# A change to a kernel

A Trainium2 kernel in raw Bass. Each change is traced through the code before it is run; then its result is given, and at the end why.

## The inputs

From the reference program:

~~~python
D_MODEL = 2048
BATCH = 1
SEQ = 256
DEPTH = 2
CHUNK = 64
N_META = 16
N_MIXERS = 2
N_MLA = (DEPTH + N_MIXERS - 1) // N_MIXERS
N_LRU = DEPTH // N_MIXERS
MLA_HEADS = 16
Q_LORA = 512
KV_LORA = 512
QK_NOPE = 128
QK_ROPE = 64
V_HEAD = 128
ROPE_THETA = 10000.0
Q_BLOCK = 128
D_RNN = D_MODEL
RNN_BLOCKS = 16
RNN_BW = D_RNN // RNN_BLOCKS
CONV_W = 4
LRU_C = 8.0
D_FF = -(-8 * D_MODEL // (3 * 256)) * 256
RMS_EPS = 1e-6
NEG_BIG = -1e30
HEAD_DIM = 64
HALF_DIM = HEAD_DIM // 2
N_MIXERS_2 = 4
N_HEADS_PER_MIXER = 8
MIX_WIDTH = N_MIXERS_2 * N_HEADS_PER_MIXER * HEAD_DIM
IN_COLS = 4 * MIX_WIDTH + N_HEADS_PER_MIXER
N_QK_NORMED = 3
DILATED_SEGMENTS = ((128, 1), (512, 4), (2048, 16))
MOBA_BLOCK = 256
MOBA_TOPK = 3
MOBA_Q_CHUNK = 64
NEG = -1e30
SCALE = HEAD_DIM ** -0.5
_drawn_inputs = setup_inputs
def setup_inputs(seed=0):
    out = dict(first_inputs(seed))
    for name, value in second_inputs(seed + 1).items():
        if name != "x":
            out[name + "_2"] = value
    return out
def setup_inputs(seed=0):
    import zlib
    import numpy as np
    out = dict(_drawn_inputs(seed))
    spreads = {}
    factors = {'norm_mix': 4.079,
     'mla_q_norm': 8.0,
     'mla_kv_norm': 8.0,
     'lru_b_gate_a': 8.0,
     'lru_b_gate_x': 8.0,
     'norm_gain_2': 4.891,
     'q_norm_gain_2': 8.0,
     'k_norm_gain_2': 8.0}
    for name, (base, spread) in spreads.items():
        noise = np.random.default_rng([zlib.crc32(name.encode()), seed]).standard_normal(out[name].shape)
        drawn = base * np.exp(spread * noise) if base else spread * noise
        out[name] = __import__('jax').numpy.asarray(drawn.astype(out[name].dtype))
    for name, factor in factors.items():
        out[name] = (out[name] * factor).astype(out[name].dtype)
    return out
~~~

## The kernel

This version passes the check below. Parts that the changes do not touch are left out, as marked.

~~~python
from contextlib import ExitStack
import concourse.bass as bass
import numpy as np
from concourse import mybir
F32 = mybir.dt.float32
F32R = mybir.dt.float32r
ALU = mybir.AluOpType
ACT = mybir.ActivationFunctionType
X = mybir.AxisListType.X
P = 128
D = 2048
KD = D // P
META = 16
SEQ = 256
# ... lines 15 to 24 left out
QK = NOPE + ROPE
VH = 128
# ... lines 27 to 32 left out
HD = 64
MIX = 2048
SCALE2 = HD ** -0.5
# ... lines 36 to 39 left out
UQ = 2 * QK
# ... lines 41 to 60 left out
def constant_tables():
    at, n = table_columns()
    out = np.zeros((P, n), np.float32)
    p = np.arange(P)
    def put(name, value):
        out[:, at[name][0]:at[name][1]] = value
    put("ident", np.eye(P))
    put("ones", 1.0)
    put("pairs", p[:, None] // HD == p[None, :] // HD)
    put("swap", p[:, None] == (p[None, :] // HD) * HD + (p[None, :] % HD + HD // 2) % HD)
    inv = np.float32(1.0) / (np.float32(10000.0) ** (np.arange(0, HD, 2, dtype=np.float32) / np.float32(HD)))
    ang = np.arange(T, dtype=np.float32)[:, None] * inv[None, :].astype(np.float32)
    row = p % HD % (HD // 2)
    sign = np.where(p % HD < HD // 2, -1.0, 1.0)
    put("cos", np.cos(ang).T[row])
    put("sin", np.sin(ang).T[row] * sign[:, None])
    chunk = np.where(np.arange(T) < META, 0, 1 + (np.arange(T) - META) // CHUNK)
    masks = np.zeros((P, MS), np.float32)
    for q0, at_key, keys in QT:
        masks[:, at_key:at_key + keys] = np.where(chunk[None, :keys] <= chunk[np.minimum(q0 + p, T - 1)][:, None], 0.0, NEG)
    put("mla_mask", masks)
    def two_tiles(f):
        return np.concatenate([f(p[:, None], p[None, :]), f(P + p[:, None], np.arange(2 * P)[None, :])], 1)
    def dilated(q, k):
        d = q - k
        count = ((d >= 0) & (d <= 128)) * 1 + ((d >= 0) & (d % 4 == 0)) + ((d >= 0) & (d % 16 == 0))
        return np.where(count > 0, np.log(np.maximum(count, 1)), NEG)
    put("dil_mask", two_tiles(dilated))
    put("causal", two_tiles(lambda q, k: np.where(k <= q, 0.0, NEG)))
    k = p[:, None]
    put("stick", np.concatenate([k < np.arange(2 * P)[None, :], k < p[None, :]], 1))
    put("after", p[:, None] > p[None, :])
# ... lines 93 to 99 stand in the diff
    with ExitStack() as ctx:
        sems = {}
        def sem(name):
            sems[name] = ctx.enter_context(nc.semaphore(name))
            return sems[name]
        def sb(name, shape, dt=F32, stack=ctx):
            return stack.enter_context(nc.sbuf_tensor(name, shape, dt))
# ... lines 107 to 110 left out
        w_hi = sb("w_hi", [P, 2, SLOT], F32R)
        w_lo = sb("w_lo", [P, 2, SLOT], F32R)
        tab = sb("tab", [P, NT])
# ... lines 114 to 118 left out
        xn = sb("xn", [P, 4, T])
        with ExitStack() as s:
# ... lines 121 to 131 left out
            kn = sb("kn", [P, 2, T], F32, s)
# ... lines 133 to 144 left out
        with ExitStack() as s:
# ... lines 146 to 152 left out
            la = sb("la", [P, 4, T], F32, s)
            lb = sb("lb", [P, 4, T], F32, s)
# ... lines 155 to 163 stand in the diff
            t2 = sb("t2", [P, 4, SEQ], F32, s)
            head_hl = sb("head_hl", [P, 2, 4, SEQ], F32R, s)
# ... lines 166 to 171 left out
            lf = sb("lf", [P, 3, 16], F32, s)
            lf_wide = sb("lf_wide", [P, 2, P], F32, s)
            cum_hi = sb("cum_hi", [P, SEQ], F32R, s)
            cum_lo = sb("cum_lo", [P, SEQ], F32R, s)
# ... lines 176 to 179 left out
            r_tok = sb("r_tok", [P, 2, 8], F32, s)
            cq = xn[:, 2, SEQ:SEQ + 16].rearrange("p (a b) -> p a b", a=2)
        ps = ctx.enter_context(nc.psum_tensor("ps", [P, 8, 512], F32))
        def tb(name, rows=slice(0, P)):
            a, b = TC[name]
            return tab[rows, a:b]
        def vc(name, i=0, n=1):
            if isinstance(i, int):
                return vec[:, VC[name] + i:VC[name] + i + n]
            return vec[:, bass.ds(VC[name] + i, n)]
        landed = [sem(f"landed{i}") for i in range(RAW)]
        first_in = sem("first_in")
        hi_half = sem("hi_half")
        lo_half = sem("lo_half")
        slot_half = sem("slot_half")
# ... lines 195 to 199 left out
        slot_done = sem("slot_done")
        pair_free = [sem("pair0_free"), sem("pair1_free")]
        tables_in = sem("tables_in")
# ... lines 203 to 209 stand in the diff
        acc_folded = sem("acc_folded")
        ln_made = sem("ln_made")
# ... lines 212 to 264 left out
        root_made = sem("root_made")
# ... lines 266 to 276 stand in the diff
        wide_cleared = sem("wide_cleared")
        rows_made = sem("rows_made")
        rows_rounded = sem("rows_rounded")
        sel_made = sem("sel_made")
        cq_summed = sem("cq_summed")
        cq_made = sem("cq_made")
# ... lines 283 to 288 left out
        r_tok_made = sem("r_tok_made")
# ... lines 290 to 320 left out
        def after(place, turns, slots=4, blocks=1):
            return Place(place.n + turns * slots, place.p[0] + turns * blocks, place.p[1] + turns * blocks)
# ... lines 323 to 325 left out
        FT = FH // 256
        FFN = [after(WO, 4), None]
# ... lines 328 to 331 left out
        B2 = after(FFN[1], 2 * (FT + 4))
        UNITS = 8
        LT = 2 * UNITS + 4
# ... lines 335 to 365 left out
        def cols(w, k0, kn, col, n=256):
            v = w.rearrange("(k p) n -> p k n", p=P)[:, k0:k0 + kn, :]
            return v[:, :, col:col + n] if isinstance(col, int) else v[:, :, bass.ds(col, n)]
# ... lines 369 to 374 stand in the diff
            if n == HEAD.n - 1:
# ... lines 376 to 385 left out
            nope, rope = slice(0, 2 * NOPE), slice(2 * NOPE, UQ)
            return [(heads[:, :, :, 0:NOPE], joint(hi, nope), joint(lo, nope)),
                    (heads[:, :, :, NOPE:QK], joint(hi, rope), joint(lo, rope))]
        def chunk_at(t, c):
            return t[:, c, :] if isinstance(c, int) else t[:, bass.ds(c, 1), :].rearrange("p o t -> p (o t)")
# ... lines 391 to 398 stand in the diff
            def load(n, rn, src, kn, width, first=False):
                if not first:
                    sp.wait_ge(lo_made, n - RAW + 1 + 4 * rn)
                sp.dma_start(slot_view(raw, n % RAW, kn, width), src).then_inc(landed[n % RAW], 16)
# ... lines 403 to 406 left out
            def tokens_in(i):
                sp.dma_start(h[:, 4 * i:4 * i + 4, :], xv[:, 4 * i:4 * i + 4, :]).then_inc(x_in[i], 16)
            tokens_in(0)
            sp.dma_start(vec[:], vecs).then_inc(vecs_in, 16)
            sp.dma_start(slot_view(raw, 0, 8, 256)[:, 0:4, :], cols(mla_w_in, 0, 4, 0)).then_inc(first_in, 16)
            sp.dma_start(slot_view(raw, 0, 8, 256)[:, 4:8, :], cols(mla_w_in, 4, 4, 0)).then_inc(landed[0], 16)
# ... lines 413 to 418 left out
            sp.dma_start(tab[:], tables).then_inc(tables_in, 16)
# ... lines 420 to 465 left out
            with sp.Fori(0, 4) as r:
# ... lines 467 to 470 left out
                for x in range(2):
                    load(LRU.n + 6 + x, LRT * r,
                         lru_y_gates[:, bass.ds(2 * r + x, 1), :], 1, WG)
            for half in range(2):
                for i in range(4):
                    load(LWO.n + 4 * half + i, 0, cols(lru_w_o, 8 * half, 8, 256 * i), 8, 256)
# ... lines 477 to 487 stand in the diff
                sp.wait_ge(y2_made, before(u, ROTATED) + 1 + PER_LAYER[ROTATED] * layer)
                for a in range(4):
                    sp.dma_start(t2[32 * a:32 * a + 32, :, :],
# ... lines 491 to 499 stand in the diff
                        unit_slots(layer, u, part)
                with sp.Fori(0, 4) as r:
                    for i in range(4):
                        k0 = KD * layer + 8 * (i // 2)
                        load(B2.n + 8 * UNITS + i, r + LT * layer,
# ... lines 505 to 507 left out
            for r in range(4):
                for x in range(2):
                    sp.wait_ge(pair_free[x], end.p[x] - 3 + r)
                    two = slice(4 * r + 2 * x, 4 * r + 2 * x + 2)
                    sp.dma_start(out_k[:, two, :], h[:, two, META:T]).then_inc(out_done, 16)
            sp.wait_ge(out_done, 8 * 16)
        @block.tensor
        def _(pe):
            def use_slot(n, rn, kn, width, k0, a_hi, a_lo, outs, first, last, moving_weights=False, at_chunk=None,
                         more=None, ahead=None):
                hi, lo = slot_view(w_hi, n % 2, kn, width), slot_view(w_lo, n % 2, kn, width)
                half = 4 if kn == 11 else kn // 2
                for k in range(kn):
                    if k == 0:
                        pe.wait_ge(lo_half, n + 1 + 4 * rn)
                    if k == half:
                        mm.then_inc(slot_half, 1)
                        pe.wait_ge(lo_made, n + 1 + 4 * rn)
                    if at_chunk is not None:
                        at_chunk(k0 + k)
                    x_of = (a_hi[:, k0 + k, :], a_lo[:, k0 + k, :])
                    if ahead is not None and k0 + k < 4:
                        x_of = (ahead[:, 0, k, :], ahead[:, 1, k, :])
                    for out, c in outs:
                        for i, (w, x) in enumerate(((hi, x_of[0]), (hi, x_of[1]), (lo, x_of[0]))):
                            l, r = (x[:, c], w[:, k, :]) if moving_weights else (w[:, k, c], x)
                            mm = pe.matmul(out, l, r, start=first and k == 0 and i == 0,
                                           stop=last and k == kn - 1 and i == 2)
                if more:
                    mm = more()
                mm.then_inc(slot_done, 1)
            def bank(b, n=T, rows=slice(0, P)):
                return ps[rows, b, 0:n]
            def pair_wait(x, count):
# ... lines 542 to 555 stand in the diff
            def turns(place, count, kn, a_hi, a_lo, tokens, at_chunk=None, behind=None, add=0):
                turn(place, add, add, kn, a_hi, a_lo, tokens, at_chunk, behind)
                with pe.Fori(1, count) as r:
                    turn(place, r + add, r + add, kn, a_hi, a_lo, tokens)
            def sum_squares(nm, blocks, tokens, b=4, of=acc):
# ... lines 561 to 565 left out
                pe.matmul(bank(b, tokens), ones[:], of[:, 0, 0:tokens], start=blocks > 2, stop=True).then_inc(ss_made, 1)
# ... lines 567 to 582 left out
            def three_passes(out, w, a, at, rows, first, last):
                for k in rows:
                    for i, (wt, x) in enumerate(((w[0], a[0]), (w[0], a[1]), (w[1], a[0]))):
                        mm = pe.matmul(out, wt[:, k, at:at + P], x[:, k, :], start=first and k == rows[0] and i == 0,
# ... lines 587 to 625 left out
            def turn_values(hs, r):
                if not isinstance(r, int) or hs > 0:
                    pe.wait_ge(mpt_out, hs + 2 * r)
                for x in range(2):
                    pe.wait_ge(vt_out, 2 * hs + x + 1 + 4 * r)
                    for tt in range(3):
                        tn = min(P, T - P * tt)
                        mm = pe.transpose(ps[0:tn, 2 + x, VH * tt:VH * tt + VH], vT[:, x, P * tt:P * tt + tn], tb("ident"))
# ... lines 634 to 720 left out
            def lru_turn(r, at_chunk=None):
                turn(LRU, LRT * r, LRT * r, 8, xh, xl, T, at_chunk,
                     {1: lambda: sum_squares(N_MIX1, 8, T)} if at_chunk else None)
                def gates(x):
# ... lines 725 to 727 left out
                    for c in range(2):
                        pe.wait_ge(xc_ready, 2 * x + c + 1 + 4 * r)
                        for g in range(2):
                            at = slice(W8 + P * (2 * c + g), W8 + P * (2 * c + g + 1))
                            hi, lo = w_hi[:, n % 2, at], w_lo[:, n % 2, at]
                            for i, (w, a) in enumerate(((hi, xc_hi), (hi, xc_lo), (lo, xc_hi))):
                                mm = pe.matmul(bank(4 + 2 * c + g), w, a[:, 2 * x + c, :], start=i == 0, stop=i == 2)
# ... lines 735 to 737 left out
                turn(after(LRU, 1), LRT * r, LRT * r, 8, x_hi[:, :, META:T], x_lo[:, :, META:T], SEQ,
                     more={2: lambda: gates(0), 3: lambda: gates(1)})
# ... lines 740 to 761 left out
            xh2, xl2 = x_hi[:, :, 0:SEQ], x_lo[:, :, 0:SEQ]
            for layer in range(2):
                def scores2(u):
                    m, is_normed, _ = unit_kind(u)
                    if is_normed:
                        pe.wait_ge(qk_made, before(u, NORMED) + 1 + PER_LAYER[NORMED] * layer)
# ... lines 768 to 773 stand in the diff
                        rows = slice(64 * (hd % 2), 64 * (hd % 2) + 64)
                        q, k = qk[rows, hd // 2, :], qk[rows, 2 + hd // 2, :]
                        if m == 1:
                            pe.matmul(ps[:, 4 + hd, 0:256], k[:, 0:P], q, start=True, stop=True)
                            mm = pe.matmul(ps[:, 4 + hd, 256:384], k[:, P:256], q[:, P:256], start=True, stop=True)
# ... lines 779 to 782 left out
                        mm = pe.matmul(low, q[:, 0:P], k[:, 0:P], start=True, stop=not forget)
# ... lines 784 to 786 left out
                        mm = pe.matmul(high, q[:, P:256], k, start=True, stop=not forget)
                        if forget:
                            pe.matmul(high, select, cum_hi[rows, :], start=False, stop=False)
                            mm = pe.matmul(high, select, cum_lo[rows, :], start=False, stop=True)
                    mm.then_inc(s_made, 1)
                def turn_probs2(u):
                    if unit_kind(u)[0] == 1:
                        pe.wait_ge(sp_made, before(u, STICK) + 1 + 2 * layer)
                        for hd in range(4):
# ... lines 796 to 798 left out
                            mm = pe.matmul(ps[:, 4 + hd, 256:384], tb("after"), w[:, 256:384], start=True, stop=True)
                        mm.then_inc(after_made, 1)
                    else:
                        pe.wait_ge(p_made, 2 * (before(u, NORMED) + 1 + PER_LAYER[NORMED] * layer))
                        for hd in range(4):
                            for a in (0, 128, 256):
                                mm = pe.transpose(ps[:, 4 + hd, a:a + P], s2[:, hd, a:a + P], tb("ident"))
                        mm.then_inc(pt_made, 1)
                def values2(u):
                    pe.wait_ge(pt_ready, 2 * (u + 1 + UNITS * layer))
                    for hd in range(4):
# ... lines 810 to 813 left out
                        mm = pe.matmul(out[:, P:256], v2[:, 1, vh], p2[:, hd, 256:384], start=False, stop=True)
                    mm.then_inc(o_made, 1)
                def both_parts(table, first_bank):
                    for x in range(2):
                        for part in range(2):
                            mm = pe.matmul(ps[:, first_bank + x, :], table[:],
# ... lines 820 to 822 left out
                def head_squares(u):
                    if unit_kind(u)[1]:
# ... lines 825 to 827 left out
                        mm = both_parts(pairs_r, 5)
                        mm.then_inc(ss2_made, 1)
                rl = LT * layer
# ... lines 831 to 833 left out
                for u in range(UNITS):
# ... lines 835 to 882 stand in the diff
                    if k % 2 == 0:
# ... lines 884 to 887 left out
                def late_half(x, chunks):
                    n = out_place.n + 2 + x
                    hi, lo = slot_view(w_hi, n % 2, 8, 256), slot_view(w_lo, n % 2, 8, 256)
                    for k in chunks:
                        if k in (8, 12):
                            pe.wait_ge((lo_half, lo_made)[k // 12], n + 1 + 4 * rl)
# ... lines 894 to 897 left out
                        for m in range(2):
                            for i, (w, a) in enumerate(((hi, xh2), (hi, xl2), (lo, xh2))):
                                mm = pe.matmul(bank(2 * x + m, SEQ), w[:, k - 8, P * m:P * m + P], a[:, k, :], start=False,
                                               stop=k == KD - 1 and i == 2)
                        if k == 11:
                            mm.then_inc(slot_half, 1)
                    return mm
                for x in range(2):
                    pair_wait(x, out_place.p[x] + rl)
# ... lines 907 to 912 left out
                late_half(0, (14, 15)).then_inc(slot_done, 1)
                late_half(1, (14, 15)).then_inc(slot_done, 1)
                with pe.Fori(1, 4) as r:
                    turn(out_place, r + rl, r + rl, 8, xh2, xl2, SEQ, ahead=head_hl)
        @block.scalar
        def _(act):
# ... lines 919 to 925 stand in the diff
                if between:
                    between()
                if n >= 2:
                    act.wait_ge(slot_done, n - 1 + 4 * rn)
# ... lines 930 to 941 left out
            def upper(nm, chunks, to, tokens, sym=0, behind=None):
                for c in range(chunks):
                    act.wait_ge(xn_made, nm.x0 + c + 1 + 16 * sym)
                    act.activation(to[:, c, 0:tokens], xn[:, c % 4, 0:tokens], ACT.Copy).then_inc(xhi_made, 1)
                    if behind:
                        behind(c)
            def split_ahead(src, to):
                for b in range(2):
                    act.activation(to[:, 0, 2 * b:2 * b + 2, :], src[:, 2 * b:2 * b + 2, :], ACT.Copy).then_inc(ahead_hi, 1)
# ... lines 951 to 956 left out
            def turn(place, rn, width, read_out, tail, before_last=None, behind_first=None, rounded=False):
                if not rounded:
                    hi(place.n + 2, rn, width)
                    if before_last:
                        before_last()
                    hi(place.n + 3, rn, width)
                if tail:
                    hi(place.n + 4, rn, tail)
                read_out(0)
                if behind_first:
                    behind_first()
                if tail:
                    hi(place.n + 5, rn, tail)
                read_out(1)
# ... lines 971 to 1239 left out
            def gained_squares(blocks):
                for b in blocks:
                    act.wait_ge(acc_made, N_GAINED.a0 + (b if b >= 2 else 0))
                    for i in range(2):
                        c = 2 * b + i
                        e = act.activation(sq[:, b % 2, i, 0:SEQ], h[:, c, META:T], ACT.Square, scale=vc("norm_final", c))
                    e.then_inc(sq_made, 1)
            hi(B2.n + 2, 0, W8)
            gained_squares(range(4))
            hi(B2.n + 3, 0, W8)
# ... lines 1250 to 1258 stand in the diff
                        act.wait_ge(mean_made, 1)
                        act.activation(r_final, ps[:, 4, 0:SEQ], ACT.Ln, bias=EPS, scale=1.0 / D).then_inc(ln_made, 1)
# ... lines 1261 to 1281 left out
                def turned(u):
# ... lines 1283 to 1285 left out
                    else:
                        act.wait_ge(pt_made, before(u, NORMED) + 1 + PER_LAYER[NORMED] * layer)
                        act.activation(p2[:, 0:2, :], ps[:, 4:6, 0:384], ACT.Copy).then_inc(pt_ready, 1)
                for u in range(UNITS):
# ... lines 1290 to 1292 left out
                    def queries_keys(x):
                        act.wait_ge(slot_done, n + x + 3 + 4 * rl)
# ... lines 1295 to 1297 left out
                        if x == 1:
                            act.wait_ge(pair_free[1], B2.p[1] + 2 * u + 1 + rl)
                            act.activation(head_hl[:, 0, :, :], t1[:], ACT.Copy).then_inc(sq2_hi, 1)
                    turn(after(B2, 2 * u), rl, W8, queries_keys if is_normed else nothing, W8,
                         before_last=(lambda: exps2(u - 1)) if u > 0 else None,
                         behind_first=token_factors if u == 0 else None, rounded=u == 0 and layer == 0)
# ... lines 1304 to 1310 stand in the diff
                            act.activation(lf[:, 1, :], lf[:, 1, :], ACT.Ln, bias=1.0).then_inc(f_act, 1)
# ... lines 1312 to 1316 left out
                    def values_gates(x):
                        act.wait_ge(slot_done, n + 4 + x + 3 + 4 * rl)
# ... lines 1319 to 1324 stand in the diff
                            if u == UNITS - 1:
                                act.wait_ge(slot_done, n + 8 + 4 * rl)
                                split(yT, (2, 3), SEQ)
                        else:
                            act.wait_ge(pair_free[1], B2.p[1] + 2 * u + 2 + rl)
# ... lines 1330 to 1358 left out
        def _(dve):
# ... lines 1360 to 1411 left out
            def turn(place, rn, width, read_out, tail):
                lo(place.n + 2, rn, width)
                lo(place.n + 3, rn, width)
                if tail:
                    lo(place.n + 4, rn, tail)
                read_out(0)
                if tail:
                    lo(place.n + 5, rn, tail)
                read_out(1)
# ... lines 1421 to 1768 left out
            for i in range(4):
# ... lines 1770 to 1773 left out
                dve.tensor_tensor(hv, ps[:, 2 * i:2 * i + 2, 0:SEQ], hv, ALU.add).then_inc(pair_free[x], 1)
                if i > 0:
                    dve.wait_ge(sq_made, N_FFN1.sq0 + i)
                    dve.wait_ge(acc_made, N_FFN1.a0 + i)
                    dve.tensor_tensor(acc[:, :, 0:SEQ], acc[:, :, 0:SEQ], sq[:, 1 - x, :, 0:SEQ],
                                      ALU.add).then_inc(acc_made, 1)
# ... lines 1780 to 1784 left out
            def gained_sums(blocks):
                for b in blocks:
                    dve.wait_ge(sq_made, N_GAINED.sq0 + b + 1)
                    dve.wait_ge(acc_made, N_GAINED.a0 + b + 1)
                    dve.tensor_tensor(acc_gained, acc_gained, sq[:, b % 2, :, 0:SEQ], ALU.add).then_inc(acc_made, 1)
# ... lines 1790 to 1794 left out
            dve.tensor_copy(pairs_r[:], tb("pairs")).then_inc(heads_rounded, 1)
            idn = TC["ident"][0]
            for r0 in (0, HD):
                sel = dve.tensor_copy(sel_r[r0:r0 + HD, :], tab[r0:r0 + HD, idn + r0:idn + r0 + 8])
            sel.then_inc(sel_made, 1)
            dve.memset(lf_wide[:], 0.0).then_inc(wide_cleared, 1)
# ... lines 1801 to 1809 stand in the diff
                    r = rstd[:, 0:SEQ]
                    if layer == 0:
                        dve.tensor_scalar(r, ps[:, 4, 0:SEQ], EPS / D, EPS * EPS, ALU.mult, ALU.add).then_inc(mean_made, 1)
                        dve.wait_ge(ss_made, N_GAINED.n0 + 1)
                        dve.wait_ge(mean_made, 1)
                        dve.scalar_tensor_tensor(r, ps[:, 5, 0:SEQ], 1.0 / D, r, ALU.mult, ALU.add).then_inc(mean_made, 1)
                    else:
                        dve.tensor_scalar(r, ps[:, 4, 0:SEQ], 1.0 / D, EPS, ALU.mult, ALU.add).then_inc(mean_made, 1)
# ... lines 1818 to 1825 left out
                def masked_scores(u, before_max=None):
                    dve.wait_ge(s_made, u + 1 + UNITS * layer)
                    if unit_kind(u)[0] == 1:
                        sd = before(u, STICK) + 2 * layer
                        dve.tensor_scalar(s2[:], S4, SCALE2, None, ALU.mult).then_inc(stick_chain, 1)
# ... lines 1831 to 1835 left out
                    dve.scalar_tensor_tensor(s2[:], S4, SCALE2, mask, ALU.mult, ALU.add).then_inc(s_masked, 1)
# ... lines 1837 to 1883 left out
                for u in range(UNITS):
# ... lines 1885 to 1895 left out
                    for i in range(4, 6):
                        if not is_normed:
                            x = i - 4
                            dve.wait_ge(slot_done, n + x + 3 + 4 * rl)
                            dve.tensor_tensor(qk[:, 2 * x:2 * x + 2, :], ps[:, 2 * x:2 * x + 2, 0:SEQ], rms(SEQ),
                                              ALU.mult).then_inc(pair_free[x], 1)
                        lo(n + i, rl, W8)
                        if u == 0 and i == 4:
# ... lines 1904 to 1912 stand in the diff
                                          ALU.subtract).then_inc(sq2_made, 1)
                    lo(n + 6, rl, W8)
# ... lines 1915 to 1933 stand in the diff
                                              lf[:, 1, :].rearrange("p (a b) -> p a b", a=2), ALU.add)
                        dve.tensor_tensor(lf[:, 2, :], lf[:, 2, :], lf[:, 1, :], ALU.add).then_inc(f_ready, 1)
                    if is_normed:
                        dve.wait_ge(ss2_made, nd + 1)
                        dve.scalar_tensor_tensor(t2[:], ps[:, 5:7, :].rearrange("p b (a t) -> p (b a) t", a=2), 1.0 / HD,
                                                 eps_r2.unsqueeze(1).broadcast_to([P, 4, SEQ]),
                                                 ALU.mult, ALU.add).then_inc(ss2_scaled, 1)
                        dve.wait_ge(rstd2_made, 1 + nd)
                        gi = (0, 0, 1, 2)[m] + 3 * layer
                        for x, gain in enumerate(("qg2", "kg2")):
                            y = dve.scalar_tensor_tensor(qk[:, 2 * x:2 * x + 2, :], qk[:, 2 * x:2 * x + 2, :], vc(gain, gi),
                                                         t2[:, 2 * x:2 * x + 2, :], ALU.mult, ALU.mult)
# ... lines 1946 to 1959 stand in the diff
                        dve.wait_ge(y2_made, 1 + rd)
                        dve.tensor_tensor(t1[:], qk[:], cos4, ALU.mult).then_inc(t2_made, 1)
                    lo(n + 7, rl, W8)
                    if rotated:
                        dve.wait_ge(halves_swapped, 64 * (1 + rd))
# ... lines 1965 to 1970 stand in the diff
                        split(yT, (2, 3), SEQ, 6 + 6 * layer)
# ... lines 1972 to 1979 stand in the diff
                masked_scores(UNITS - 1, lambda: lo(out_place.n + 1, rl, W8))
                split(yT, (4, 5, 6), SEQ, 6 + 6 * layer)
                lo(out_place.n + 2, rl, W8)
                probabilities(UNITS - 1)
                lo(out_place.n + 3, rl, W8)
# ... lines 1985 to 1999 left out
def kernel(**inputs):
# ... lines 2001 to 2007 left out
    vecs = np.concatenate([
# ... lines 2009 to 2011 left out
        heads(a["q_norm_gain_2"]), heads(a["k_norm_gain_2"]),
# ... lines 2013 to 2024 stand in the diff
        "lru_w_o": a["lru_w_o"][0], "ffn_w_gu": a["ffn_w_gu"], "ffn_w_down": a["ffn_w_down"],
        "w_in_2": w_in_2, "w_out_2": a["w_out_2"],
    }
    arrays = {k: np.ascontiguousarray(v) for k, v in arrays.items()}
# ... lines 2029 to 2031 left out
    build(nc, outT=outT, **aps)
    r = run_bass_kernel_spmd(nc, [{k + "_dram": v for k, v in arrays.items()}], core_ids=[0])
    return np.ascontiguousarray(r.results[0]["outT_dram"].T).reshape(1, SEQ, D)
~~~

## The check

Each version is built for the chip and then run in the instruction-level simulator with its race detector on. The run must end, and the outputs must be finite and agree with the reference within bounds. A version can fail by a data race, a semaphore race, a deadlock, NaN or inf, wrong values, a read of memory that it has not written, or a refusal by the build. The simulator fills memory that was never written with NaN and refuses most reads of bytes that still belong to an earlier tile.

## Change 1, to the kernel above

~~~diff
--- before.py
+++ after.py
@@ -93,7 +93,7 @@
     put("upto8", 8.0 * (p[:, None] <= p[None, :]))
     put("ones8", 8.0)
     return out
-def build(nc, xT, vecs, tables, wf, mla_w_in, mla_w_uq, mla_w_ukv, mla_w_o, lru_w_in, lru_y_gates,
+def build(nc, xT, vecs, tables, w_vf, mla_w_in, mla_w_uq, mla_w_ukv, mla_w_o, lru_w_in, lru_y_gates,
           lru_w_o, ffn_w_gu, ffn_w_down, w_in_2, w_out_2, outT):
     VC, NV = vector_columns()
     TC, NT = table_columns()
@@ -155,9 +155,6 @@
             lt = sb("lt", [P, 4, T], F32, s)
             lvec = sb("lvec", [P, 6, KD], F32, s)
         with ExitStack() as s:
-            wf_raw = sb("wf_raw", [P, 2, KD * 8], F32, s)
-            wf_hl = sb("wf_hl", [P, KD, 16], F32R, s)
-            fT = xn[0:16, 1, 0:SEQ]
             yT = sb("yT", [P, KD, SEQ], F32, s)
             qk = sb("qk", [P, 4, SEQ], F32, s)
             t1 = sb("t1", [P, 4, SEQ], F32, s)
@@ -203,7 +200,6 @@
         ones_made = sem("ones_made")
         vecs_in = sem("vecs_in")
         x_in = [sem(f"x_in{i}") for i in range(4)]
-        wf_in = sem("wf_in")
         sq_made = sem("sq_made")
         acc_made = sem("acc_made")
         ss_made = sem("ss_made")
@@ -266,11 +262,7 @@
         scan_step = sem("scan_step")
         lru_out = sem("lru_out")
         y_read = sem("y_read")
-        wfhi_made = sem("wfhi_made")
-        wf_ready = sem("wf_ready")
-        f_made = sem("f_made")
-        fT_made = sem("fT_made")
-        f_turned = sem("f_turned")
+        f_out = sem("f_out")
         f_chain = sem("f_chain")
         f_act = sem("f_act")
         f_ready = sem("f_ready")
@@ -369,6 +361,8 @@
         def slot_view(t, i, kn, n):
             return t[:, i, 0:kn * n].rearrange("p (k n) -> p k n", k=kn)
         def pieces(n, width, half):
+            if n in VF_SLOTS:
+                width = WVF
             a = first_part(width)
             w = slice(0, a) if half == 0 else slice(a, width)
             r, hi, lo = raw[:, n % RAW, w], w_hi[:, n % 2, w], w_lo[:, n % 2, w]
@@ -391,8 +385,11 @@
         W8 = 8 * 256
         W11 = 11 * 256
         WG = W8 + 4 * P
+        VF = 256 + 8
+        WVF = 8 * VF
+        VF_SLOTS = (B2.n + 4, B2.n + 6)
         def first_part(width):
-            return {W8: 4 * 256, W11: 4 * 256, WG: 4 * 256, 4 * UQ: 2 * UQ}[width]
+            return {W8: 4 * 256, W11: 4 * 256, WG: 4 * 256, WVF: 4 * VF, 4 * UQ: 2 * UQ}[width]
         block = ctx.enter_context(nc.Block())
         @block.sync
         def _(sp):
@@ -477,11 +474,15 @@
             square(LWO, lru_w_o, 2)
             ffn(1)
             w2 = w_in_2.rearrange("l d n -> (l d) n").rearrange("(k p) n -> p k n", p=P)
+            wvf2 = w_vf.rearrange("l d n -> (l d) n").rearrange("(k p) n -> p k n", p=P)
             wo2 = w_out_2.rearrange("l d n -> (l d) n").rearrange("(k p) n -> p k n", p=P)
             def unit_slots(layer, u, part):
                 for i in range(4):
                     c0, k0 = MIX * (2 * part + i % 2) + 256 * u, KD * layer + 8 * (i // 2)
-                    load(B2.n + 4 * part + i, 2 * u + LT * layer, w2[:, k0:k0 + 8, c0:c0 + 256], 8, 256)
+                    if u == 0 and part == 1 and i % 2 == 0:
+                        load(B2.n + 4 + i, LT * layer, wvf2[:, k0:k0 + 8, :], 8, VF)
+                    else:
+                        load(B2.n + 4 * part + i, 2 * u + LT * layer, w2[:, k0:k0 + 8, c0:c0 + 256], 8, 256)
                     if u > 0 and part == 0 and i == 2 and unit_kind(u - 1)[2]:
                         swap_halves(layer, u - 1)
             def swap_halves(layer, u):
@@ -491,9 +492,6 @@
                                  qk[32 * (a ^ 1):32 * (a ^ 1) + 32, :, :]).then_inc(halves_swapped, 16)
             for layer in range(2):
                 unit_slots(layer, 0, 0)
-                if layer == 0:
-                    sp.wait_ge(slot_done, B2.n)
-                    sp.dma_start(wf_raw[:].rearrange("p a b -> p (a b)"), wf).then_inc(wf_in, 16)
                 unit_slots(layer, 0, 1)
                 for u in range(1, UNITS):
                     for part in range(2):
@@ -542,14 +540,14 @@
                 if not isinstance(count, int) or count > 0:
                     pe.wait_ge(pair_free[x], count)
             def turn(place, rn, rp, kn, a_hi, a_lo, tokens, at_chunk=None, behind=None, values=False,
-                     more=None, ahead=None):
+                     more=None, ahead=None, value_cols=256):
                 for i in range(4):
                     x, last = i % 2, i >= 2
                     if not last:
                         pair_wait(x, place.p[x] + rp)
                     moving = values and x == 0
-                    use_slot(place.n + i, rn, kn, 256, kn * last, a_hi, a_lo,
-                             [(bank(2 * x + m, 256 if moving else tokens), slice(P * m, P * m + P)) for m in range(2)],
+                    use_slot(place.n + i, rn, kn, value_cols if moving else 256, kn * last, a_hi, a_lo,
+                             [(bank(2 * x + m, value_cols if moving else tokens), slice(P * m, P * m + P)) for m in range(2)],
                              not last, last, moving, at_chunk if x == 0 else None, (more or {}).get(i), ahead)
                     if behind and i in behind:
                         behind[i]()
@@ -768,6 +766,8 @@
                     if m == 3:
                         pe.wait_ge(sel_made, 1)
                         pe.wait_ge(rows_made, 1 + layer)
+                    if u == 1:
+                        pe.wait_ge(rows_made, 1 + layer)
                     if u > 0:
                         pe.wait_ge(y_made, u + UNITS * layer)
                     for hd in range(4):
@@ -835,48 +835,34 @@
                     place = after(B2, 2 * u)
                     turn(place, rl, rl, 8, xh2, xl2, SEQ, normed(N_LAYER[layer]) if u == 0 else None,
                          layer_sums if u == 0 else None)
-                    if u == 0:
-                        pe.wait_ge(wf_ready, 1 + layer)
-                        pe.matmul(ps[0:16, 7, 0:SEQ], wf_hl[:, 0, :], xh2[:, 0, :], start=True, stop=False)
-                        pe.matmul(ps[0:8, 7, 0:SEQ], wf_hl[:, 0, 0:8], xl2[:, 0, :], start=False, stop=False)
-                        for k in range(1, KD):
-                            pe.matmul(ps[0:8, 7, 0:SEQ], wf_hl[:, k, 0:8], xl2[:, k, :], start=False, stop=False)
-                            mm = pe.matmul(ps[0:16, 7, 0:SEQ], wf_hl[:, k, :], xh2[:, k, :], start=False, stop=k == KD - 1)
-                        mm.then_inc(f_made, 1)
-                    else:
+                    if u > 0:
                         turn_probs2(u - 1)
-                    def turn_forget():
-                        pe.wait_ge(fT_made, 1 + layer)
+                    def turn_factors():
                         pe.wait_ge(rstd_made, R_MADE[layer])
-                        for tt in range(2):
-                            for part in range(2):
-                                mm = pe.matmul(ps[:, 4, 8 * tt:8 * tt + 8], fT[:, P * tt:P * tt + P],
-                                               tab[0:16, TC["ident"][0] + 8 * part:TC["ident"][0] + 8 * part + 8],
-                                               start=part == 0, stop=part == 1)
-                        mm.then_inc(f_turned, 1)
                         for tt in range(2):
                             mm = pe.matmul(ps[:, 4, 32 + 8 * tt:40 + 8 * tt], rstd[:, P * tt:P * tt + P],
                                            tab[:, TC["ident"][0]:TC["ident"][0] + 8], start=True, stop=True)
                         mm.then_inc(r_turned, 1)
                     def sum_forget():
                         pe.wait_ge(f_ready, 1 + layer)
-                        pe.matmul(ps[:, 4, 16:24], tb("upto8"), lf[:, 2, 0:8], start=True, stop=True)
-                        pe.matmul(ps[:, 4, 24:32], tb("ones8"), lf[:, 2, 0:8], start=True, stop=False)
-                        pe.matmul(ps[:, 4, 24:32], tb("upto8"), lf[:, 2, 8:16], start=False, stop=True)
-                        pe.matmul(ps[:, 4, 256:384], lf_wide[:, 0, :], tb("upto8"), start=True, stop=True)
-                        pe.matmul(ps[:, 4, 384:512], lf_wide[:, 0, :], tb("ones8"), start=True, stop=False)
-                        pe.matmul(ps[:, 4, 384:512], lf_wide[:, 1, :], tb("upto8"), start=False,
+                        pe.matmul(ps[:, 7, 16:24], tb("upto8"), lf[:, 2, 0:8], start=True, stop=True)
+                        pe.matmul(ps[:, 7, 24:32], tb("ones8"), lf[:, 2, 0:8], start=True, stop=False)
+                        pe.matmul(ps[:, 7, 24:32], tb("upto8"), lf[:, 2, 8:16], start=False, stop=True)
+                        pe.matmul(ps[:, 7, 256:384], lf_wide[:, 0, :], tb("upto8"), start=True, stop=True)
+                        pe.matmul(ps[:, 7, 384:512], lf_wide[:, 0, :], tb("ones8"), start=True, stop=False)
+                        pe.matmul(ps[:, 7, 384:512], lf_wide[:, 1, :], tb("upto8"), start=False,
                                   stop=True).then_inc(cq_summed, 1)
                     def behind_first(u=u):
                         if u > 0:
                             values2(u - 1)
                         else:
-                            turn_forget()
+                            turn_factors()
                         head_squares(u)
                     behind = {0: behind_first}
-                    if u == 0:
+                    if u == 1:
                         behind[1] = sum_forget
-                    turn(after(place, 1), rl, rl, 8, xh2, xl2, SEQ, behind=behind, values=True)
+                    turn(after(place, 1), rl, rl, 8, xh2, xl2, SEQ, behind=behind, values=True,
+                         value_cols=VF if u == 0 else 256)
                     scores2(u)
                 out_place = after(B2, 2 * UNITS)
                 def result_split(k):
@@ -919,7 +905,7 @@
             def hi(n, rn, width, wider=False, between=None):
                 act.wait_ge(landed[n % RAW], 16 * (n // RAW + 1) + 16 * rn)
                 if n >= 2:
-                    act.wait_ge(slot_done if wider else slot_half, n - 1 + 4 * rn)
+                    act.wait_ge(slot_done if wider or n == VF_SLOTS[0] else slot_half, n - 1 + 4 * rn)
                 for r, h_part, _ in pieces(n, width, 0):
                     e = act.activation(h_part, r, ACT.Copy)
                 e.then_inc(hi_half, 1)
@@ -1250,9 +1236,6 @@
             gained_squares(range(4, 8))
             for layer in range(2):
                 rl = LT * layer
-                if layer == 0:
-                    act.wait_ge(wf_in, 16)
-                act.activation(wf_hl[:, :, 0:8], chunk_at(wf_raw, layer).rearrange("p (a b) -> p a b", b=8), ACT.Copy).then_inc(wfhi_made, 1)
                 def token_factors():
                     if layer == 0:
                         act.wait_ge(ss_made, N_GAINED.n0 + 1)
@@ -1304,7 +1287,7 @@
                     if u > 0:
                         turned(u - 1)
                     def head_rsqrt():
-                        if u == 0:
+                        if u == 1:
                             act.wait_ge(f_chain, 3 + 3 * layer)
                             act.activation(lf[:, 1, :], lf[:, 1, :], ACT.Exp, scale=-1.0).then_inc(f_act, 1)
                             act.wait_ge(f_act, 1 + 2 * layer)
@@ -1319,6 +1302,8 @@
                         if x == 0:
                             if u == 0:
                                 act.wait_ge(r_tok_made, 1 + layer)
+                                act.activation(lf[:, 0, :].rearrange("p (a b) -> p a b", a=2), ps[:, 0:2, 256:VF],
+                                               ACT.Copy).then_inc(f_out, 1)
                             for tt in range(2):
                                 c = act.activation(v2[:, tt, :], ps[:, tt, 0:256], ACT.Copy, scale=r_tok[:, tt, 0:1])
                             c.then_inc(pair_free[0], 1)
@@ -1801,9 +1786,6 @@
             dve.wait_ge(wide_cleared, 1)
             for layer in range(2):
                 rl = LT * layer
-                dve.wait_ge(wfhi_made, 1 + layer)
-                dve.tensor_tensor(wf_hl[:, :, 8:16], chunk_at(wf_raw, layer).rearrange("p (a b) -> p a b", b=8),
-                                  wf_hl[:, :, 0:8].bitcast(F32), ALU.subtract).then_inc(wf_ready, 1)
                 def token_means():
                     nm = N_LAYER[layer]
                     dve.wait_ge(ss_made, nm.n0 + 1)
@@ -1904,9 +1886,6 @@
                             token_means()
                     if u > 0:
                         turned(u - 1)
-                    else:
-                        dve.wait_ge(f_made, 1 + layer)
-                        dve.tensor_copy(fT, ps[0:16, 7, 0:SEQ]).then_inc(fT_made, 1)
                     if is_normed:
                         dve.wait_ge(sq2_hi, 1 + nd)
                         dve.tensor_tensor(head_hl[:, 1, :, :], t1[:], head_hl[:, 0, :, :].bitcast(F32),
@@ -1915,19 +1894,9 @@
                     if u > 0:
                         gated_result(u - 1)
                     else:
-                        dve.wait_ge(f_turned, 1 + layer)
                         dve.wait_ge(r_turned, 1 + layer)
                         dve.tensor_copy(r_tok[:].rearrange("p a b -> p (a b)"), ps[:, 4, 32:48]).then_inc(r_tok_made, 1)
-                        dve.wait_ge(r_tok_made, 1 + layer)
-                        for tt in range(2):
-                            f = dve.scalar_tensor_tensor(lf[:, 0, 8 * tt:8 * tt + 8], ps[:, 4, 8 * tt:8 * tt + 8],
-                                                         r_tok[:, tt, 0:1], vc("fb2", 8 * layer, 8), ALU.mult, ALU.add)
-                        f.then_inc(f_chain, 1)
-                        dve.wait_ge(f_chain, 1 + 3 * layer)
-                        dve.scalar_tensor_tensor(lf[:, 1, :], lf[:, 0, :], -1.0, lf[:, 0, :],
-                                                 ALU.mult, ALU.max).then_inc(f_chain, 1)
-                        dve.tensor_scalar(lf[:, 2, :], lf[:, 0, :], -1.0, 0.0, ALU.mult, ALU.max).then_inc(f_chain, 1)
-                        dve.wait_ge(f_chain, 3 + 3 * layer)
+                    if u == 1:
                         dve.wait_ge(f_act, 2 + 2 * layer)
                         for c in (0, HD):
                             dve.tensor_tensor(lf_wide[:, :, c:c + 8], lf[:, 2, :].rearrange("p (a b) -> p a b", a=2),
@@ -1946,14 +1915,6 @@
                         y.then_inc(y2_made if rotated else qk_made, 1)
                     if u == UNITS - 1:
                         split_ahead(yT, head_hl, 2 * layer)
-                    if u == 0:
-                        dve.wait_ge(cq_summed, 1 + layer)
-                        dve.tensor_scalar(xn[:, 2, SEQ:SEQ + 16], ps[:, 4, 16:32], -SCALE2, None,
-                                          ALU.mult).then_inc(cq_made, 1)
-                        dve.tensor_copy(cum_hi[:], ps[:, 4, 256:512]).then_inc(rows_rounded, 1)
-                        dve.wait_ge(rows_rounded, 1 + layer)
-                        dve.tensor_tensor(cum_lo[:], ps[:, 4, 256:512], cum_hi[:].bitcast(F32),
-                                          ALU.subtract).then_inc(rows_made, 1)
                     if rotated:
                         cos4 = tb("cos")[:, 0:SEQ].unsqueeze(1).broadcast_to([P, 4, SEQ])
                         sin4 = tb("sin")[:, 0:SEQ].unsqueeze(1).broadcast_to([P, 4, SEQ])
@@ -1965,6 +1926,14 @@
                         dve.tensor_tensor(t2[:], t2[:], sin4, ALU.mult).then_inc(t2_made, 1)
                         dve.wait_ge(t2_made, 2 + 2 * rd)
                         dve.tensor_tensor(qk[:], t1[:], t2[:], ALU.add).then_inc(qk_made, 1)
+                    if u == 1:
+                        dve.wait_ge(cq_summed, 1 + layer)
+                        dve.tensor_scalar(xn[:, 2, SEQ:SEQ + 16], ps[:, 7, 16:32], -SCALE2, None,
+                                          ALU.mult).then_inc(cq_made, 1)
+                        dve.tensor_copy(cum_hi[:], ps[:, 7, 256:512]).then_inc(rows_rounded, 1)
+                        dve.wait_ge(rows_rounded, 1 + layer)
+                        dve.tensor_tensor(cum_lo[:], ps[:, 7, 256:512], cum_hi[:].bitcast(F32),
+                                          ALU.subtract).then_inc(rows_made, 1)
                     lo(n + 8, rl, W8)
                     dve.wait_ge(slot_done, n + 4 + 1 + 3 + 4 * rl)
                     if u == UNITS - 1:
@@ -1972,8 +1941,19 @@
                     if u == 0:
                         dve.wait_ge(rstd_made, R_MADE[layer])
                     dve.tensor_tensor(g2[:], ps[:, 2:4, 0:SEQ], rms(SEQ), ALU.mult).then_inc(pair_free[1], 1)
+                    if u == 0:
+                        dve.wait_ge(f_out, 1 + layer)
+                        for tt in range(2):
+                            f = dve.scalar_tensor_tensor(lf[:, 0, 8 * tt:8 * tt + 8], lf[:, 0, 8 * tt:8 * tt + 8],
+                                                         r_tok[:, tt, 0:1], vc("fb2", 8 * layer, 8), ALU.mult, ALU.add)
+                        f.then_inc(f_chain, 1)
                     if u < UNITS - 1:
                         lo(n + 9, rl, W8)
+                    if u == 0:
+                        dve.wait_ge(f_chain, 1 + 3 * layer)
+                        dve.scalar_tensor_tensor(lf[:, 1, :], lf[:, 0, :], -1.0, lf[:, 0, :],
+                                                 ALU.mult, ALU.max).then_inc(f_chain, 1)
+                        dve.tensor_scalar(lf[:, 2, :], lf[:, 0, :], -1.0, 0.0, ALU.mult, ALU.max).then_inc(f_chain, 1)
                     if layer == 0 and u in (1, 2, 3, 4):
                         final_h(range(4 * u - 4, 4 * u))
                 out_place = after(B2, 2 * UNITS)
@@ -2013,12 +1993,12 @@
         np.broadcast_to(a["forget_bias_2"].reshape(1, 16), (P, 16))], axis=1)
     assert vecs.shape[1] == vector_columns()[1]
     w_in_2 = a["w_in_2"]
-    wf = w_in_2[:, :, 4 * MIX:].reshape(2 * KD, P, 8).transpose(1, 0, 2).reshape(P, -1)
+    w_vf = np.concatenate([w_in_2[:, :, 2 * MIX:2 * MIX + 256], w_in_2[:, :, 4 * MIX:]], axis=2)
     y = a["lru_w_in"][0][D // 2:, D:].reshape(KD // 2, P, 8, 256).transpose(1, 2, 0, 3).reshape(P, 8, -1)
     gates = np.stack([a["lru_w_gate_a"][0], a["lru_w_gate_x"][0]], axis=1).transpose(2, 0, 1, 3).reshape(P, 8, -1)
     arrays = {
         "xT": np.concatenate([a["meta_tokens"], a["x"][0]], axis=0).T,
-        "vecs": vecs, "tables": constant_tables(), "wf": wf,
+        "vecs": vecs, "tables": constant_tables(), "w_vf": w_vf,
         "mla_w_in": a["mla_w_in"][0], "mla_w_uq": a["mla_w_uq"][0], "mla_w_ukv": a["mla_w_ukv"][0],
         "mla_w_o": a["mla_w_o"][0], "lru_w_in": a["lru_w_in"][0],
         "lru_y_gates": np.concatenate([y, gates], axis=2),
~~~

### Trace

1. Hunks in order.
- `build` takes `w_vf` for `wf`.
- `wf_raw`, `wf_hl`, `fT` go, so later SBUF buffers of that scope move.
- Semaphores `wf_in`, `wfhi_made`, `wf_ready`, `f_made`, `fT_made`, `f_turned` go; `f_out` comes.
- `pieces` widens slots `B2.n+4` and `B2.n+6` to `WVF`; `first_part` gets its entry.
- SP loads those two slots from `wvf2`; the `wf` DMA goes.
- `turn` gains `value_cols`; `scores2` waits on `rows_made` at u=1.
- PE: forget matmuls into bank 7 go; `turn_forget` becomes `turn_factors`; `sum_forget` moves from bank 4, u=0 to bank 7, u=1.
- ACT: `hi` waits on `slot_done` for the first wide slot; Exp/Ln move to u=1; the forget columns are copied to `lf`.
- DVE: the bias chain moves to the end of u=0, the sums and rows to u=1.
- Host: `w_vf` is formed.

2. Host and load. With u=0, part=1, i even, `c0 = MIX * 2`, so the old columns were 2*MIX..2*MIX+256. `w_vf` joins these with the 8 columns from 4*MIX, giving [2, 2048, 264]. `wvf2[:, k0:k0+8, :]` with k0 = 16*layer + 0 or 8 is [128, 8, 264], equal to `slot_view(raw, .., 8, VF)`. The slot needs 2112 elements; `W11` is 2816 and `WG` is 2560, both already used in these slots. No overrun. The raw slot's earlier content is guarded by `lo_made`, which is per whole slot.

3. Rounding. `pieces` is called with W8 but sets `width = WVF` by n. n is a Python number there (rn carries the layer), so layer 1 gets it too. `first_part` keys are 2048, 2816, 2560, 2112 and 1536, all different; 2112 maps to 1056. The names `WVF` and `VF_SLOTS` are assigned before the block bodies run.

4. Could the wide first half overwrite a weight still in use? Let n = B2.n. Slot n+4 writes 0..1056 where slot n+2 was split at 1024, so 1024..1056 belongs to n+2's second half. `slot_half` would be too early. `act.wait_ge(slot_done if wider or n == VF_SLOTS[0] else slot_half, n - 1 + 4 * rn)` gives slot_done >= n+3, which is slot n+2 finished. For n+6 the former holder is n+4, also split at 1056, so `slot_half` suffices. For n+8 the first half writes 0..1024, inside the 0..1056 already read; the rest waits on `slot_done`. The body of `lo` is left out; its low part subtracts the high part, so it must follow the `hi` of the same slot, which is behind the same wait. That closes on the printed wait.

5. Does the stronger wait block ACT? `hi(place.n + 4)` formerly ended after slot_done n+3 anyway for its second half, before `read_out(0)`. Of `hi` and `lo`, PE's slots n+2 and n+3 need only earlier ones. No cycle.

6. The matmul. For i = 0 and 2, `moving` is true: stationary x[:, c] is 128 by 128 and moving w[:, k, :] is 264 wide, output `bank(m, 264)`: 1056 bytes of a 2048-byte bank. i=1 and 3 stay at 256. Both value slots have `width` 264, so the chunk stride matches. The three hi/lo products are those the old forget product made. Result: ps[:, tt, 256:264] is tokens by 8 heads, before the rstd factor.

7. ACT reads it in `values_gates(0)` after slot_done n+7, that is slot n+6 finished, which is the last slot for banks 0 and 1. `ps[:, 0:2, 256:VF]` is [P, 2, 8] and `lf[:, 0, :]` split by a=2 is the same. The increment of `pair_free[0]` is on a later ACT instruction; the Trainium skill calls the ScalarE queue strict FIFO, and the two v2 reads already share one increment on the last. PE cannot refill banks 0 and 1 before it.

8. DVE at the end of u=0: waits `f_out` 1+layer, then `lf[:, 0] * r_tok + fb2`. The direct wait on `r_tok_made` is gone. Is the pointer scalar stale? The Trainium skill warns that program order does not make a same-engine read-after-write safe. Here ACT waits `r_tok_made, 1 + layer` before the instruction that raises `f_out`, so the wait on `f_out` covers it. Next the two ops reading `lf[:, 0]` wait `f_chain, 1 + 3 * layer`. In-place update is element for element.

9. Circular wait at u=0? ACT runs hi(n+6), hi(n+7), hi(n+8), values_gates(0), hi(n+9). DVE does lo(n+7), lo(n+8), waits slot_done n+8, g2, then `f_out`, then lo(n+9). `f_out` needs hi(n+8), hence slot n+6 used by PE, and `r_tok_made`, which DVE raises much earlier after `r_turned`. PE raises `r_turned` behind slot n+4. Nothing points forward.

10. u=1 counts, layer 0. `f_chain` is 3 after DVE u=0. ACT's `head_rsqrt` at u=1 waits 3, Exp, waits f_act 1, Ln makes 2. DVE waits f_act 2, then reads lf[:, 1] and its own lf[:, 2]. The removed `dve.wait_ge(f_chain, 3 + 3 * layer)` is implied, since ACT waited for 3. Layer 1: f_chain 4, 5, 6; waits 4 and 6; f_act 3 and 4. These match.

11. `sum_forget` behind[1] at u=1: PE has done slots n+4, values2(0), head_squares(1), slot n+5, then waits f_ready. DVE reaches f_ready after lo(n+6), gated_result(0) and f_act 2; ACT's Exp/Ln need only f_chain. DVE's lo(n+6) needs hi(n+6), which needs slot n+4 finished. Nothing here needs slots n+6 or n+7. The call site of `head_rsqrt` is left out; as the removed u=0 chain came after lo(n+6) and before lo(n+7), it must stand at a place consistent with this.

12. Bank 7 at u=1. Who still uses it? Scores of u=0 and their transposes occupy 4..7. `values2(0)` waits `pt_ready, 2 * (u + 1 + UNITS * layer)`, both evacuations, before sum_forget. The bank of values2's output is left out. If it were bank 7, DVE's gated_result(0) precedes f_ready on DVE; if bank 4, no overlap. `both_parts(pairs_r, 5)` uses 5 and 6. Inside bank 7 the groups run one after another with disjoint columns, each finished before the next start, so a cleared `has_written` costs no open sum.

13. Then scores2(1) writes bank 7 (hd 3). DVE reads it for `cq`, `cum_hi` and `cum_lo`, now after the rotation and hence after `qk_made`. The added `if u == 1: pe.wait_ge(rows_made, 1 + layer)` holds PE until the last such read; the earlier reads are ahead on the same queue. DVE waits cq_summed, raised before slots n+6 and n+7, so no cycle through lo(n+8).

14. Bank 4 at u=0: turn_factors writes 32:48 after rstd_made, DVE copies to r_tok before its later `qk_made` that scores2(0) waits on, if unit 0 is normed. `unit_kind` is left out; the old bank 4 reads at u=0 stood before the rotation too and had the same cover.

15. Consumers of cq and cum rows are m == 3, which waits `rows_made, 1 + layer`. MIX columns at 256 per unit with m running to 3 make these late units; u=1 precedes them. `xn[:, 2, SEQ:SEQ + 16]` lies beyond the 256 columns the layers use. Layer 1 rewrites come after layer 0's last scores.

16. Removed waits: `wf_in`, `f_made`, `fT_made` guarded only removed accesses. The moved buffers shift by 2 KiB over older scopes' space; the printed writes to them come after the FFN. SBUF use falls.

17. Weighing: no fault found. The riskiest access is the hi write over columns 1024..1056 of slot n+4, closed by the `slot_done` condition; next is bank 7 at u=1, closed by the `pt_ready` and `rows_made` waits. Left-out bodies (`lo`, `values2`, `unit_kind`) leave a small remainder. The forecast is a pass.

Verdict before the run: it passes the check (chance of passing: 87 in 100).

### Result

The version passed the check.

## Why change 1 passed

A near version failed with a data race:

~~~text
RaceCondition: Single-core race (core 0)
WRITE(w_hi) without proper synchronization with prior op READ(w_hi) which is PE instruction #17364, but this WRITE is only synchronized with PE instructions through #17362.
Prior Instruction I-8377 :  PE Matmult out=[dt.float32@ps_set:[[4096, 128], [1, 256]]] in=[dt.float32r@x_lo_set+3264:[[4352, 128], [1, 256]], dt.float32r@w_hi_set+3840:[[5632, 128], [1, 128]]] start_tensor_calc=False stop_tensor_calc=False tile_size=(128, 128) tile_position=(0, 0) 
[cut]
~~~

From that version to this one:

~~~diff
--- before.py
+++ after.py
@@ -906,5 +906,5 @@
                 act.wait_ge(landed[n % RAW], 16 * (n // RAW + 1) + 16 * rn)
                 if n >= 2:
-                    act.wait_ge(slot_done if wider else slot_half, n - 1 + 4 * rn)
+                    act.wait_ge(slot_done if wider or n == VF_SLOTS[0] else slot_half, n - 1 + 4 * rn)
                 for r, h_part, _ in pieces(n, width, 0):
                     e = act.activation(h_part, r, ACT.Copy)
~~~

The new value slot `B2.n + 4` has chunks of 264 columns, so `first_part` cuts it at 4 * 264 = 1056. The slot before it in the same half of `w_hi`, `B2.n + 2`, is cut at 4 * 256 = 1024. `slot_half` is raised after that slot's chunk 3, so it frees only columns 0 to 1023. The first-half copy of `B2.n + 4` also overwrites columns 1024 to 1055, the start of chunk 4.

`slot_done if wider or n == VF_SLOTS[0] else slot_half` makes that copy wait until the whole earlier slot is done.

The near version keeps `slot_half`. Its message fits: `w_hi_set+3840` is 2816 + 1024, the first column of chunk 4 in the second half of `w_hi`, and `x_lo_set+3264` is 12 * 272, k0 + k = 8 + 4. The write was synchronized only through PE #17362, likely the last matmul of chunk 3, and the read is #17364. The message as printed does not name the write; it is likely the copy for `B2.n + 4`.

Before the change both slots were cut at 1024, so `slot_half` was enough. `B2.n + 6` follows a slot cut at 1056 and needs nothing more. The rule comes from the code and the message.

The trace in hindsight. Step 4 decided it: it set the cut at 1056 against the old cut at 1024, and the near version's read at column 1024 is the one it foresaw. Steps 4, 11, 12, 14 and 15 rested partly on left-out lines: the body of `lo`, the call of `head_rsqrt`, the bank of `values2`, `unit_kind`, and the other uses of `xn`. Step 16's "SBUF use falls" was also not derivable, since it needs the larger of scopes that are partly unprinted. The pass settles for the simulator that no race or deadlock arose there; on a chip it is not run.

To carry over. When one weight slot in a rotating buffer is made wider, compare the split point of each half-slot write with the split point of the slot it replaces: a half-release covers only the columns below the old split.
